# A change to a kernel

A Trainium2 kernel in Tile. Each change is traced through the code before it is run; then its result is given, and at the end why.

## The inputs

From the reference program:

~~~python
D_MODEL = 1024
BATCH = 1
SEQ = 1024
DEPTH = 1
ML_H = 4
ML_HD = D_MODEL // 8
ML_W = ML_H * ML_HD
ML_CONV = 4
ML_CHUNK = 64
ATT_H = 8
ATT_KV = 2
ATT_HD = 64
ATT_W = ATT_H * ATT_HD
WINDOW = 128
ATT_BLOCK = WINDOW
ROPE_THETA = 10000.0
MIX_W = ML_W + ATT_W
IN_COLS = 4 * ML_W + 2 * ML_H + ATT_W + 2 * ATT_KV * ATT_HD
D_FF = 2816
FFN_CONV = 3
N_MOD = 6
RMS_EPS = 1e-6
kernel_name = "hybrid_mlstm_swa_convffn_layer"
_drawn_inputs = setup_inputs
def setup_inputs(seed: int = 0) -> dict:
    key = jax.random.key(seed)
    ks = jax.random.split(key, 24)
    f32 = jnp.float32
    nrm = lambda k, shp, s: jax.random.normal(k, shp, f32) * s
    gain = lambda k, shp: 1.0 + 0.05 * jax.random.normal(k, shp, f32)
    L = DEPTH
    f_bias = jnp.linspace(3.0, 6.0, ML_H, dtype=f32)[None, :] + nrm(ks[7], (L, ML_H), 0.1)
    return {
        "x": nrm(ks[0], (BATCH, SEQ, D_MODEL), 1.0),
        "c": nrm(ks[1], (BATCH, D_MODEL), 1.0),
        "w_ada": nrm(ks[2], (L, D_MODEL, N_MOD * D_MODEL), 0.5 * D_MODEL ** -0.5),
        "b_ada": nrm(ks[3], (L, N_MOD * D_MODEL), 0.02),
        "pre_mix_g": gain(ks[4], (L, D_MODEL)),
        "w_in": nrm(ks[5], (L, D_MODEL, IN_COLS), D_MODEL ** -0.5),
        "ml_conv_w": nrm(ks[6], (L, ML_CONV, 2 * ML_W), ML_CONV ** -0.5),
        "ml_conv_b": nrm(ks[8], (L, 2 * ML_W), 0.02),
        "ml_i_b": nrm(ks[9], (L, ML_H), 0.1),
        "ml_f_b": f_bias,
        "ml_norm_g": gain(ks[10], (L, ML_H, ML_HD)),
        "attn_sinks": nrm(ks[11], (L, ATT_H), 1.0),
        "attn_norm_g": gain(ks[12], (L, ATT_W)),
        "w_out": nrm(ks[13], (L, MIX_W, D_MODEL), MIX_W ** -0.5),
        "post_mix_g": gain(ks[14], (L, D_MODEL)),
        "pre_ffn_g": gain(ks[15], (L, D_MODEL)),
        "w_up": nrm(ks[16], (L, D_MODEL, 2 * D_FF), D_MODEL ** -0.5),
        "ffn_conv_w": nrm(ks[17], (L, FFN_CONV, 2 * D_FF), FFN_CONV ** -0.5),
        "ffn_conv_b": nrm(ks[18], (L, 2 * D_FF), 0.02),
        "w_down": nrm(ks[19], (L, D_FF, D_MODEL), D_FF ** -0.5),
        "post_ffn_g": gain(ks[20], (L, D_MODEL)),
    }
def setup_inputs(seed=0):
    import zlib
    import numpy as np
    out = dict(_drawn_inputs(seed))
    spreads = {}
    factors = {'pre_mix_g': 3.941,
     'ml_conv_b': 64.0,
     'ml_i_b': 200.0,
     'ml_norm_g': 7.908,
     'attn_sinks': 22.9,
     'attn_norm_g': 4.366,
     'post_mix_g': 4.058,
     'pre_ffn_g': 2.942,
     'ffn_conv_b': 7.449,
     'post_ffn_g': 4.208}
    for name, (base, spread) in spreads.items():
        noise = np.random.default_rng([zlib.crc32(name.encode()), seed]).standard_normal(out[name].shape)
        drawn = base * np.exp(spread * noise) if base else spread * noise
        out[name] = __import__('jax').numpy.asarray(drawn.astype(out[name].dtype))
    for name, factor in factors.items():
        out[name] = (out[name] * factor).astype(out[name].dtype)
    return out
~~~

## The kernel

This version passes the check below. Parts that the changes do not touch are left out, as marked.

~~~python
import math
from contextlib import ExitStack
import numpy as np
import concourse.bass as bass
import concourse.tile as tile
from concourse import mybir
from concourse._compat import with_exitstack
F32 = mybir.dt.float32
F32R = mybir.dt.float32r
AF = mybir.ActivationFunctionType
ALU = mybir.AluOpType
AX = mybir.AxisListType
PSUM = bass.MemoryType.PSUM
DRAM = bass.MemoryType.DRAM
P = 128
D = 1024
S = 1024
NB = S // P
KD = D // P
ML_H = 4
HD = 128
ATT_H = 8
DFF = 2816
NFF = DFF // P
EPS = 1e-6
NEG = -1e30
C_BADA = 0
C_PREMIX = C_BADA + 48
C_PREFFN = C_PREMIX + 8
C_POSTMIX = C_PREFFN + 8
C_POSTFFN = C_POSTMIX + 8
C_MIXG = C_POSTFFN + 8
C_MLCW = C_MIXG + 8
C_MLCB = C_MLCW + 32
C_FCW = C_MLCB + 8
C_FCB = C_FCW + 3 * 2 * NFF
NCOL = C_FCB + 2 * NFF
K_ID = 0
K_COS = K_ID + 128
K_SIN = K_COS + 256
NCONST = K_SIN + 256
VG = 264
VW = HD + 2
ATT0 = ML_H * VW
MIXC = ATT0 + 512
@with_exitstack
def layer_kernel(
    ctx: ExitStack,
    tc: tile.TileContext,
    x: bass.AP,
    xt: bass.AP,
    w_ada: bass.AP,
    c: bass.AP,
    w_vg: bass.AP,
    w_in: bass.AP,
    w_out: bass.AP,
    w_up: bass.AP,
    w_down: bass.AP,
    cols: bass.AP,
    rows: bass.AP,
    consts: bass.AP,
    out: bass.AP,
    dbg=None,
):
    nc = tc.nc
    V, A, G, T = nc.vector, nc.scalar, nc.gpsimd, nc.tensor
    def f(ap):
        return ap.bitcast(F32)
    def bc(ap, axis, shape):
        return ap.unsqueeze(axis).to_broadcast(shape)
    def split(hi, lo, src, eng=V):
        return A.copy(hi, src), eng.tensor_tensor(lo, src, f(hi), op=ALU.subtract)
    def mm3(ps, lh, ll, rh, rl, first, last):
        T.matmul(ps, lh, rh, start=first, stop=False)
        T.matmul(ps, lh, rl, start=False, stop=False)
        return T.matmul(ps, ll, rh, start=False, stop=last)
    def rstd_of(dst, ssq, n):
        G.tensor_scalar(dst, ssq, 1.0 / n, EPS, op0=ALU.mult, op1=ALU.add)
        G.tensor_tensor(dst, dst, neghalf[:, : dst.shape[1]], op=ALU.pow)
    cp = ctx.enter_context(tc.tile_pool(name="const", bufs=1))
    drp = ctx.enter_context(tc.tile_pool(name="scratch", bufs=1, space=DRAM))
    ident = cp.tile([P, P], F32, name="ident")
    cv = cp.tile([P, NCOL], F32, name="cv")
    rw = cp.tile([P, 16], F32, name="rw")
    ones = cp.tile([P, P], F32, name="ones")
    neghalf = cp.tile([P, 8], F32, name="neghalf")
    mod = cp.tile([P, 48], F32, name="mod")
    gains = cp.tile([P, 4, 8], F32, name="gains")
    nsink = cp.tile([P, 8], F32, name="nsink")
    g_mix, g_ffn, p_mix, p_ffn = (gains[:, i, :] for i in range(4))
    g_dram = drp.tile([2, D], F32, name="g_dram")
    u_dram = drp.tile([2, 32, P], F32, name="u_dram")
    x1_dram = drp.tile([S, D], F32, name="x1_dram")
    hp = ctx.enter_context(tc.tile_pool(name="hT", bufs=1))
    mixp = ctx.enter_context(tc.tile_pool(name="mix", bufs=1))
    wp = ctx.enter_context(tc.tile_pool(name="w", bufs=1))
    px = ctx.enter_context(tc.tile_pool(name="psum_x", bufs=1, space=PSUM))
    adap = tc.alloc_tile_pool(name="ada", bufs=1, side="right")
    py = tc.alloc_tile_pool(name="psum_y", bufs=1, space=PSUM)
    mm = lambda name: px.tile([P, 512], F32, tag="mm", bufs=2, name=name)
    pB = lambda name: px.tile([P, 512], F32, tag="B", bufs=2, name=name)
    pA = lambda name: py.tile([P, 512], F32, tag="A", bufs=2, name=name)
    pC = lambda name: py.tile([P, 512], F32, tag="C", bufs=2, name=name)
    def block_tile(b, name):
        return mixp.tile([P, MIXC], F32, tag=f"mix{b}", name=name)
    def transposed_pair(i, name):
        return tuple(hp.tile([P, KD, 512], F32R, tag=f"{part}{i}", name=f"{name}{part}{i}") for part in ("hi", "lo"))
    def w_raw(name):
        return wp.tile([P, 4 * VG], F32, tag="raw", bufs=3, name=name)
    def w_pair(name):
        return tuple(wp.tile([P, 4 * VG], F32R, tag=part, bufs=3, name=f"{name}{part}") for part in ("hi", "lo"))
    rests = {}
    def w_unit(src, w, name, engs=(V,), dst=None):
        raw = w_raw(f"{name}raw")
        nc.sync.dma_start(raw[:, :w], src)
        hi, lo = (dst or w_pair)(name)
        n = w // len(engs)
        for i, eng in enumerate(engs):
            s = slice(i * n, (i + 1) * n)
            rests[name] = split(hi[:, s], lo[:, s], raw[:, s], eng)[1]
        return hi, lo
    cb = adap.tile([P, D], F32, name="cb")
    ubk = adap.tile([P, 4 + S], F32, name="ubk")
    yp = tc.alloc_tile_pool(name="first_qk", bufs=1, side="right")
    ap0 = tc.alloc_tile_pool(name="start", bufs=1, side="right")
    xT = ap0.tile([P, KD, S], F32, name="xT")
    ch8, th8 = (ap0.tile([KD, P], F32, name=n) for n in ("ch8", "th8"))
    eps = ap0.tile([P, 1], F32, name="eps")
    V.memset(ones, 1.0)
    V.memset(neghalf, -0.5)
    V.memset(eps, EPS)
    def ada_load(j, w):
        nc.sync.dma_start(w, w_ada[j * P : (j + 1) * P, :])
        return w
    def ada_sum(j, w):
        return V.scalar_tensor_tensor(w, w, 0.5, cb, op0=ALU.mult, op1=ALU.mult, accum_out=mod[:, j : j + 1])
    def behind(dma, mm_):
        tc.add_manual_dep(dma.ins, mm_.ins.name, mybir.DependencyInfo(mybir.DependencyClass.Sync, mybir.DependencyReason.DATA), reason="load in step")
    def order(later, earlier):
        tc.add_manual_dep(later.ins, earlier.ins.name, mybir.DependencyInfo(mybir.DependencyClass.NoSync, mybir.DependencyReason.DATA), reason="order")
    def mod_shift(part, k0, k1):
        s = slice(8 * part + k0, 8 * part + k1)
        V.tensor_tensor(mod[:, s], mod[:, s], cv[:, C_BADA + 8 * part + k0 : C_BADA + 8 * part + k1], op=ALU.add)
    def mod_gain(dst, part, base, k0, k1, plus):
        mod_shift(part, k0, k1)
        V.scalar_tensor_tensor(
            dst[:, k0:k1], mod[:, 8 * part + k0 : 8 * part + k1], plus,
            cv[:, base + k0 : base + k1], op0=ALU.add, op1=ALU.mult,
        )
    units = []
    NU = 22
    def ensure(n):
        while len(units) < min(n, NU):
            u = len(units)
            if u in (4, 5):
                units.append(w_unit(w_vg[u - 4], 4 * VG, f"w{u}"))
            else:
                units.append(w_unit(w_in[u if u < 4 else u - 2], 1024, f"w{u}"))
    front = tc.manual_schedule()
    front.__enter__()
    hT = [transposed_pair(i, "hT") for i in range(2)]
    ssq = cp.tile([P, NB], F32, name="ssq")
    rst = cp.tile([P, NB], F32, name="rst")
    gb = cp.tile([P, KD], F32, name="gb")
    sqs = [block_tile(i, f"sq{i}")[:, :D] for i in (0, 1, 3)]
    acc = block_tile(2, "acc")[:, :D]
    def x_load(k):
        nc.sync.dma_start(xT[:, k, :], xt[k * P : (k + 1) * P, :])
    def ada_tile(k, i, j):
        if k % 4 == 0:
            return ap0.tile([P, D], F32, tag=f"w{i}", name=f"ada{j}")
        return block_tile((4, 6, 0)[k % 4 - 1] + i, f"ada{j}")[:, :D]
    adas = {}
    def ada_pair(k, which=(0, 1)):
        for i in which:
            j = (8 + k, k)[i]
            adas[j] = ada_load(j, ada_tile(k, i, j))
    first = []
    def first_load(u, i):
        if len(first) <= u:
            raw = w_raw(f"w{u}raw")
            units.append(w_pair(f"w{u}"))
            first.append((raw, *units[u]))
        c = slice(512 * i, 512 * (i + 1))
        nc.sync.dma_start(first[u][0][:, c], w_in[u][:, c])
    def first_split(u, i):
        raw, hi, lo = (t[:, 512 * i : 512 * (i + 1)] for t in first[u])
        return lambda: A.copy(hi, raw), lambda: V.tensor_tensor(lo, raw, f(hi), op=ALU.subtract)
    nc.scalar.dma_start(ch8, c.rearrange("o (k m) -> (o k) m", k=KD))
    x_load(0)
    nc.sync.dma_start(ident, consts[:, K_ID : K_ID + P])
    for k in range(1, KD):
        x_load(k)
    ada_pair(0, (0,))
    nc.sync.dma_start(cv, cols)
    ada_pair(0, (1,))
    first_load(0, 0)
    ada_pair(1, (0,))
    first_load(1, 0)
    ada_pair(1, (1,))
    first_load(0, 1)
    first_load(1, 1)
    ada_pair(2)
    nc.sync.dma_start(rw, rows.to_broadcast([P, 16]))
    def shift_gain(k):
        c = slice(k, k + 1)
        V.tensor_tensor(mod[:, c], mod[:, c], cv[:, C_BADA + k : C_BADA + k + 1], op=ALU.add)
        V.scalar_tensor_tensor(g_mix[:, c], mod[:, 8 + k : 9 + k], cv[:, C_PREMIX + k : C_PREMIX + k + 1], gb[:, c], op0=ALU.mult, op1=ALU.add)
    halves_ = [slice(512 * t, 512 * (t + 1)) for t in range(2)]
    def h_scale(k, ts, r):
        V.scalar_tensor_tensor(xT[:, k, ts], xT[:, k, ts], g_mix[:, k : k + 1], r, op0=ALU.mult, op1=ALU.mult)
    def h_part(k, t):
        hk = xT[:, k, halves_[t]]
        hi, lo = (part[:, k, :] for part in hT[t])
        sh = mod[:, k : k + 1]
        return (
            lambda: A.activation(hi, hk, AF.Identity, bias=sh),
            lambda: V.scalar_tensor_tensor(lo, hk, sh, f(hi), op0=ALU.add, op1=ALU.subtract),
        )
    def x_square(k, ts):
        A.activation((acc if k == 0 else sqs[k % 3])[:, ts], xT[:, k, ts], AF.Square)
    def x_add(k, ts):
        V.tensor_tensor(acc[:, ts], acc[:, ts], sqs[k % 3][:, ts], op=ALU.add)
    whole = slice(0, S)
    warm = pC("warm")
    x_square(0, whole)
    A.activation(th8, ch8, AF.Tanh, scale=0.5)
    V.scalar_tensor_tensor(ch8, th8, 1.0, ch8, op0=ALU.add, op1=ALU.mult)
    cbs = []
    for h in range(2):
        cbs.append((mm, pB)[h](f"cb{h}"))
        for i in range(4):
            k = 4 * h + i
            T.matmul(cbs[h][:, i * P : (i + 1) * P], ident[:KD, k : k + 1].to_broadcast([KD, P]), ch8, start=True, stop=True)
    for i in range(13):
        T.matmul(warm[:, :P], ones, ones, start=True, stop=True)
    x_square(1, whole)
    x_add(1, whole)
    for k in range(2, KD - 1):
        x_square(k, whole)
        x_add(k, whole)
        if k in (3, 4):
            h = k - 3
            A.copy(cb[:, 512 * h : 512 * (h + 1)], cbs[h])
    k = KD - 1
    for t in range(2):
        x_square(k, halves_[t])
    for t in range(2):
        x_add(k, halves_[t])
        pss = pA(f"ss{t}")
        bs = slice(4 * t, 4 * t + 4)
        for b in range(4 * t, 4 * t + 4):
            T.matmul(pss[:, b : b + 1], acc[:, b * P : (b + 1) * P], ones[:, 0:1], start=True, stop=True)
        A.activation(rst[:, bs], pss[:, bs], AF.Identity, bias=eps, scale=1.0 / D)
        G.tensor_tensor(rst[:, bs], rst[:, bs], neghalf[:, bs], op=ALU.pow)
    ada_pair(3)
    rbc = block_tile(3, "rbc")[:, :D]
    rbs = [p("rb") for p in (mm, pB)]
    for b in range(NB):
        T.matmul(rbs[b // 4][:, b % 4 * P : (b % 4 + 1) * P], rst[:, b : b + 1].to_broadcast([P, P]), ident, start=True, stop=True)
    for i in range(5):
        T.matmul(warm[:, :P], ones, ones, start=True, stop=True)
    V.scalar_tensor_tensor(gb, cv[:, C_BADA + 8 : C_BADA + 16], 1.0, cv[:, C_PREMIX : C_PREMIX + 8], op0=ALU.add, op1=ALU.mult)
    def ada_sums(k):
        for j in (8 + k, k):
            ada_sum(j, adas[j])
            yield
        shift_gain(k)
    for _ in ada_sums(0):
        pass
    second_sums = ada_sums(1)
    next(second_sums)
    w0, w1 = first_split(0, 0), first_split(1, 0)
    w0[0]()
    h0, h1 = h_part(0, 0), h_part(0, 1)
    h_scale(0, halves_[0], rbs[0])
    h0[0]()
    w0[1]()
    h0[1]()
    A.copy(rbc[:, :512], rbs[0])
    w1[0]()
    w1[1]()
    h_scale(0, halves_[1], rbs[1])
    h1[0]()
    h1[1]()
    A.copy(rbc[:, 512:], rbs[1])
    for _ in second_sums:
        pass
    def h_chunk(k):
        if k and k + 3 < KD:
            ada_pair(k + 3)
        sums = ada_sums(k + 2) if k + 2 < KD else iter(())
        if k + 1 < KD:
            h_scale(k + 1, whole, rbc)
            for t in range(2):
                cast, rest = h_part(k + 1, t)
                cast()
                next(sums, None)
                rest()
        next(sums, None)
        if k == 0:
            for u in range(2):
                for do in first_split(u, 1):
                    do()
        ensure({1: 3, 3: 4}.get(k, 0))
    ada_left = list(range(16, 48))
    def ada_bg(pool, after=None):
        j = ada_left.pop(0)
        did = ada_sum(j, ada_load(j, pool.tile([P, D], F32, tag="w", bufs=2, name=f"ada{j}")))
        if after is not None:
            order(did, after)
    ends = {}
    def token_group(u, n, evac):
        (h0, l0), (h1, l1) = units[u], units[u + 1]
        uh = [h0[:, : 4 * n].rearrange("p (k n) -> p k n", k=4), h1[:, : 4 * n].rearrange("p (k n) -> p k n", k=4)]
        ul = [l0[:, : 4 * n].rearrange("p (k n) -> p k n", k=4), l1[:, : 4 * n].rearrange("p (k n) -> p k n", k=4)]
        pairs = [(b, h) for p in (0, NB - 2) for h in range(2) for b in (p, p + 1)]
        todo = pairs[:4] + [(b, h) for b in range(2, NB - 2) for h in range(2)] + pairs[4:]
        tiles = {}
        for b, h in todo:
            hi, lo = hT[b // 4]
            ts = slice((b % 4) * P, (b % 4 + 1) * P)
            if b not in tiles:
                tiles[b] = mm(f"tg{u}_{b}")
            ps = tiles[b]
            for k in range(4 * h, 4 * h + 4):
                ends[u, b] = mm3(ps[:, :n], hi[:, k, ts], lo[:, k, ts], uh[h][:, k % 4, :], ul[h][:, k % 4, :], k == 0, k == KD - 1)
            if h:
                evac(b, ps)
    pkv = [p(f"kv{i}") for i in range(2) for p in (pA, pC)]
    pv = [p(f"v{i}") for i in range(2) for p in (mm, pB)]
    def passes(k):
        if k == 0:
            return [(n, b) for t in range(2) for n in range(2) for b in range(4 * t, 4 * t + 4)]
        return [(n, b) for n in ((0, 1) if k < KD - 1 else (1, 0)) for b in range(NB)]
    for k in range(KD):
        h_chunk(k)
        for n, b in passes(k):
                hi, lo = hT[b // 4]
                ts = slice((b % 4) * P, (b % 4 + 1) * P)
                uh, ul = (part[:, (k % 4) * 256 : (k % 4 + 1) * 256] for part in units[2 * (k // 4) + n])
                ps = (pkv, pv)[n][b // 2][:, 256 * (b % 2) : 256 * (b % 2 + 1)]
                mm3(ps, hi[:, k, ts], lo[:, k, ts], uh, ul, k == 0 and b % 2 == 0, k == KD - 1 and b % 2 == 1)
    V.tensor_scalar(nsink, rw[:, 8:16], -1.0, None, op0=ALU.mult)
    front.__exit__(None, None, None)
    ap0.release()
    mix = [block_tile(b, f"mix{b}") for b in range(NB)]
    vscale = 0.25 / math.sqrt(HD)
    def mix_v(b):
        return mix[b][:, :ATT0].rearrange("p (h v) -> p h v", h=ML_H)
    def mix_chunk(b, k):
        return mix_v(b)[:, k, :HD] if k < ML_H else mix[b][:, ATT0 + (k - ML_H) * P : ATT0 + (k - ML_H + 1) * P]
    ap_ = tc.alloc_tile_pool(name="att", bufs=1, side="right")
    khi = ap_.tile([P, S], F32R, name="khi")
    klo = ap_.tile([P, S], F32R, name="klo")
    vat = ap_.tile([P, NB, 2, 65], F32, name="vat")
    G.memset(vat[:, :, :, 64:65], 1.0)
    trig = ap_.tile([P, 2, NB, 32], F32, name="trig")
    nc.scalar.dma_start(trig.rearrange("p t b f -> p (t b f)"), consts[:, K_COS:])
    cos, sin = trig[:, 0], trig[:, 1]
    gates = cp.tile([P, 64], F32, name="gates")
    def rope(dst, src, b, nh):
        cb_ = cos[:, b, :].unsqueeze(1).unsqueeze(1).to_broadcast([P, nh, 2, 32])
        sb_ = sin[:, b, :].unsqueeze(1).to_broadcast([P, nh, 32])
        ta = ap_.tile([P, 256], F32, tag="ra", bufs=2, name=f"ra{b}_{nh}")
        tb = ap_.tile([P, 256], F32, tag="rb", bufs=2, name=f"rb{b}_{nh}")
        ta = ta[:, : nh * 64].rearrange("p (h t f) -> p h t f", h=nh, t=2)
        tb = tb[:, : nh * 64].rearrange("p (h t f) -> p h t f", h=nh, t=2)
        V.tensor_tensor(ta, src, cb_, op=ALU.mult)
        V.tensor_tensor(tb[:, :, 0, :], src[:, :, 1, :], sb_, op=ALU.mult)
        V.tensor_tensor(tb[:, :, 1, :], src[:, :, 0, :], sb_, op=ALU.mult)
        G.tensor_tensor(dst[:, :, 0, :], ta[:, :, 0, :], tb[:, :, 0, :], op=ALU.subtract)
        G.tensor_tensor(dst[:, :, 1, :], ta[:, :, 1, :], tb[:, :, 1, :], op=ALU.add)
    krs = {}
    def k_turn(b):
        ps = pkv[b // 2][:, 256 * (b % 2) : 256 * (b % 2 + 1)]
        kr = krs[b] = ap_.tile([P, 256], F32, tag="qr", bufs=2, name=f"kr{b}")
        rope(kr[:, :P].rearrange("p (h t f) -> p h t f", h=2, t=2),
             ps[:, :P].rearrange("p (h t f) -> p h t f", h=2, t=2), b, 2)
        A.copy(vat[:, b, :, :64], ps[:, P : 2 * P].rearrange("p (v d) -> p v d", v=2))
    def k_split(b):
        pk = pB(f"pk{b}")
        T.transpose(pk[:, :P], krs[b][:, :P], ident)
        ts = slice(b * P, (b + 1) * P)
        split(khi[:, ts], klo[:, ts], pk[:, :P])
    later = ap_.tile([P, P], F32, name="later")
    G.memset(later, 1.0)
    G.affine_select(later, later, pattern=[[1, P]], compare_op=ALU.is_ge, fill=0.0, base=-1, channel_multiplier=-1)
    rsta = cp.tile([P, NB], F32, name="rsta")
    marks = []
    def att_front(gi, b, ps):
        qr = ap_.tile([P, 256], F32, tag="qr", bufs=2, name=f"qr{gi}_{b}")
        rope(qr.rearrange("p (h t f) -> p h t f", h=4, t=2),
             ps[:, :256].rearrange("p (h t f) -> p h t f", h=4, t=2), b, 4)
        pq = pB(f"pq{gi}_{b}")
        for i in range(2):
            T.transpose(pq[:, i * P : (i + 1) * P], qr[:, i * P : (i + 1) * P], ident)
        qhi = ap_.tile([P, 256], F32R, tag="qhi", bufs=2, name=f"qhi{gi}_{b}")
        qlo = ap_.tile([P, 256], F32R, tag="qlo", bufs=2, name=f"qlo{gi}_{b}")
        A.activation(qhi, pq[:, :256], AF.Copy, scale=0.125)
        marks.append(V.scalar_tensor_tensor(qlo, pq[:, :256], 0.125, f(qhi), op0=ALU.mult, op1=ALU.subtract))
        ngm = ap_.tile([P, 4], F32, tag="ngm", bufs=3, name=f"ngm{gi}_{b}")
        mx = ap_.tile([P, 4], F32, tag="mx", bufs=3, name=f"mx{gi}_{b}")
        es = ap_.tile([P, 4], F32, tag="es", bufs=4, name=f"es{gi}_{b}")
        sinks = rw[:, 8:16].rearrange("p (v j) -> p j v", v=2)[:, 2 * gi : 2 * gi + 2, :]
        nsk = nsink.rearrange("p (v j) -> p j v", v=2)[:, 2 * gi : 2 * gi + 2, :]
        sm = ap_.tile([P, 4, P], F32, tag="sm", bufs=4, name=f"sm{gi}_{b}")
        kn = P if b == 0 else 2 * P
        ks = slice((b + 1) * P - kn, (b + 1) * P)
        pss = [pA(f"s{gi}_{b}_{v}")[:, : 2 * kn].rearrange("p (j k) -> p j k", j=2) for v in range(2)]
        for i in range(2):
            for n, (qt, kt) in enumerate(((qhi, khi), (qhi, klo), (qlo, khi))):
                for v in range(2):
                    r = slice(64 * v, 64 * v + 64)
                    T.matmul(pss[v][:, i, :], qt[r, i * P : (i + 1) * P], kt[r, ks], start=n == 0, stop=n == 2)
        smv = sm.rearrange("p (j v) k -> p v j k", v=2)
        for v in range(2):
            si = smv[:, v]
            if b == 0:
                A.copy(si, pss[v])
                G.affine_select(si, si, pattern=[[0, 2], [-1, P]], compare_op=ALU.is_ge, fill=NEG, base=0, channel_multiplier=1)
            else:
                A.copy(si, pss[v][:, :, P:])
                V.copy_predicated(si, bc(later.bitcast(mybir.dt.uint32), 1, [P, 2, P]), pss[v][:, :, :P])
        V.tensor_reduce(mx, sm, axis=AX.X, op=ALU.max)
        V.scalar_tensor_tensor(ngm.rearrange("p (j v) -> p j v", v=2), mx.rearrange("p (j v) -> p j v", v=2), -1.0, nsk, op0=ALU.mult, op1=ALU.min)
        for i in range(4):
            A.activation(sm[:, i, :], sm[:, i, :], AF.Exp, bias=ngm[:, i : i + 1])
        V.tensor_tensor(es.rearrange("p (j v) -> p j v", v=2), ngm.rearrange("p (j v) -> p j v", v=2), sinks, op=ALU.add)
        A.activation(es, es, AF.Exp)
        return sm, es
    def att_back(gi, b, sm, den):
        pt = pB(f"pt{gi}_{b}").rearrange("p (a b) -> p a b", a=4)
        for i in range(4):
            T.transpose(pt[:, i, :], sm[:, i, :], ident)
        pT = ap_.tile([P, 4, P], F32, tag="pT", bufs=4, name=f"pT{gi}_{b}")
        A.copy(pT, pt)
        pTs = [(pT, vat[:, max(b - 1, 0)])]
        if b:
            pN = ap_.tile([P, 4, P], F32, tag="pT", bufs=4, name=f"pN{gi}_{b}")
            G.affine_select(pN, pT, pattern=[[0, 4], [1, P]], compare_op=ALU.is_ge, fill=0.0, base=0, channel_multiplier=-1)
            G.affine_select(pT, pT, pattern=[[0, 4], [-1, P]], compare_op=ALU.is_ge, fill=0.0, base=-1, channel_multiplier=1)
            pTs.insert(0, (pN, vat[:, b]))
        po = pC(f"po{gi}_{b}")[:, :260].rearrange("p (j v d) -> p j v d", j=2, v=2)
        for i in range(4):
            for n, (pt_, va) in enumerate(pTs):
                T.matmul(po[:, i // 2, i % 2, :], pt_[:, i, :], va[:, i % 2, :], start=n == 0, stop=n == len(pTs) - 1)
        V.tensor_tensor(den.rearrange("p (j v) -> p j v", v=2), den.rearrange("p (j v) -> p j v", v=2), po[:, :, :, 64], op=ALU.add)
        V.reciprocal(den, den)
        V.tensor_tensor(
            mix[b][:, ATT0:].rearrange("p (v g j d) -> p g v j d", v=2, g=2, j=2)[:, gi],
            po.rearrange("p j v d -> p v j d")[:, :, :, :64],
            bc(den.rearrange("p (j v) -> p v j", v=2), 3, [P, 2, 2, 64]),
            op=ALU.mult,
        )
        if gi == 1:
            sq = ap_.tile([P, 4, P], F32, tag="sm", bufs=4, name=f"asq{b}")
            A.activation(sq.rearrange("p a b -> p (a b)"), mix[b][:, ATT0:], AF.Square, accum_out=ssq[:, b : b + 1])
            rstd_of(rsta[:, b : b + 1], ssq[:, b : b + 1], 512)
            G.tensor_scalar(mix[b][:, ATT0:], mix[b][:, ATT0:], rsta[:, b : b + 1], 0.0, op0=ALU.mult, op1=ALU.add)
    def v_evac(b, p, ps):
        A.activation(mix_v(b)[:, 2 * p : 2 * p + 2, :HD], ps.rearrange("p (h v) -> p h v", h=2), AF.Copy, scale=vscale)
    second = tc.manual_schedule(engines={mybir.EngineType.DVE})
    second.__enter__()
    ensure(6)
    for b in range(NB):
        v_evac(b, 1, pv[b // 2][:, 256 * (b % 2) : 256 * (b % 2 + 1)])
    def v_gates(b, ps):
        v_evac(b, 0, ps[:, :256])
        A.copy(gates.rearrange("p (g b) -> p g b", g=8)[:, :, b], ps[:, 256:264])
        if b + 2 < NB:
            k_turn(b + 2)
        k_split(b)
        if b == 6:
            ensure(8)
        ada_bg(ap_)
        if b == 3:
            ensure(7)
    for b in range(NB):
        G.memset(mix_v(b)[:, :, HD : HD + 1], vscale)
    k_turn(0)
    k_turn(1)
    token_group(4, VG, v_gates)
    V.tensor_tensor(gates.rearrange("p (g b) -> p g b", g=8), gates.rearrange("p (g b) -> p g b", g=8), bc(rw[:, 0:8], 2, [P, 8, NB]), op=ALU.add)
    ensure(8)
    second.__exit__(None, None, None)
    rows_ = []
    def att_group(u, gi):
        pending = []
        def ev(b, ps):
            pending.append((gi, b, *att_front(gi, b, ps)))
            for _ in range(1 + gi):
                ada_bg(ap_, marks[-1])
            if len(pending) > 2:
                att_back(*pending.pop(0))
            if gi == 1 and b == 3:
                rows_.extend(gates_rows())
            if gi == 1 and b == 7:
                gates_columns(*rows_)
        token_group(u, 256, ev)
# ... lines 501 to 503 left out
    gcol = cp.tile([P, 4, 32], F32, name="gcol")
    gt_ = yp.tile([P, D], F32, tag="yk", name="gate_rows")
    R = 32
# ... lines 507 to 513 left out
    A.activation(tA, tA, AF.Exp)
    V.tensor_scalar(tB, tA, 2.0, None, op0=ALU.add)
    V.reciprocal(tB, tB)
    V.tensor_tensor(tA, tA, tB, op=ALU.mult)
    V.tensor_tensor(tB, tA, tA, op=ALU.mult)
    V.tensor_scalar(tC, tB, 1.0 / 17.0, None, op0=ALU.mult)
    for n in (15, 13, 11, 9, 7, 5, 3):
        V.scalar_tensor_tensor(tC, tC, 1.0 / n, tB, op0=ALU.add, op1=ALU.mult)
    V.scalar_tensor_tensor(tC, tC, 1.0, tA, op0=ALU.add, op1=ALU.mult)
    V.tensor_scalar(tA, gf_, 0.0, None, op0=ALU.min)
    V.scalar_tensor_tensor(tC, tC, -2.0, tA, op0=ALU.mult, op1=ALU.add)
    def gates_rows():
        pg = pC("pg")
        order(T.transpose(pg[:32, 0:P], gi_, ident), ends[8, 3])
        T.transpose(pg[:32, P : 2 * P], tC, ident)
# ... lines 529 to 535 left out
        V.tensor_copy(arow, pg[:R, P : 2 * P])
        V.tensor_tensor_scan(brow, ones[:R, :], arow, 0.0, op0=ALU.mult, op1=ALU.add)
        V.tensor_tensor(arow, irow, brow, op=ALU.subtract)
        V.tensor_tensor_scan(crow, arow, arow, NEG, op0=ALU.max, op1=ALU.max)
# ... lines 540 to 568 left out
    def gates_columns(arow, frow, wrow, t1, t2, t3, mprev):
        pg2 = pC("pg2")
        for i, r in enumerate((arow, frow, wrow)):
            turned = T.transpose(pg2[:, 32 * i : 32 * i + 32], r, ident[:R, :R])
            if i == 0:
                order(turned, ends[8, 7])
        V.tensor_scalar(t2, ident[:R, :R], t1[:, 0:1], None, op0=ALU.mult)
        T.matmul(pg2[:, 96:128], ones[:R, :], t2, start=True, stop=True)
        V.tensor_copy(gcol, pg2[:, 0:128].rearrange("p (a b) -> p a b", a=4))
    a_c, fl_c, ws_c, dec_c = (gcol[:, i, :] for i in range(4))
# ... lines 579 to 582 left out
    lp = tc.alloc_tile_pool(name="ml", bufs=1, side="right")
    def conv_chunk(u, ch, name):
# ... lines 585 to 588 left out
        if kind == "q":
            ub = wp.tile([P, 4 + S], F32, tag="ub", bufs=1, name=f"ub{name}")
        else:
            ub = ubk if h % 2 == 0 else lp.tile([P, 4 + S], F32, tag="ubk", name=f"ub{name}")
# ... lines 593 to 598 left out
        y = (yp, lp)[h % 2].tile([P, S], F32, tag=f"y{kind}", name=f"y{name}")
# ... lines 600 to 607 left out
    def ml_head(h, q, k):
        ub = lp.tile([P, 2, NB, P], F32, tag="U", bufs=2, name=f"U{h}")
# ... lines 610 to 614 left out
        sums = lp.tile([P, 8], F32, tag="sums", bufs=2, name=f"sums{h}")
        tmp = lp.tile([P, 8], F32, tag="mtmp", bufs=2, name=f"mtmp{h}")
        Cst = None
        for g in range(2):
            cs = slice(8 * h + 4 * g, 8 * h + 4 * g + 4)
            us, es = (ub[:, i, 4 * g : 4 * g + 4, :] for i in range(2))
            dm = lp.tile([P, 4, P], F32, tag="dm", bufs=2, name=f"dm{h}_{g}")
# ... lines 622 to 624 left out
            qw = lp.tile([P, 4, P], F32, tag="qw", bufs=2, name=f"qw{h}_{g}")
# ... lines 626 to 632 left out
            sq = lp.tile([P, 4, P], F32, tag="sq", bufs=2, name=f"sq{h}_{g}")
            V.tensor_tensor(sq, pS.rearrange("p (a b) -> p a b", a=4), dm, op=ALU.mult)
            kw = lp.tile([P, 4, P], F32, tag="kw", bufs=2, name=f"kw{h}_{g}")
            V.tensor_tensor(kw, pK.rearrange("p (a b) -> p a b", a=4), bc(ws_c[:, cs], 2, [P, 4, P]), op=ALU.mult)
            for i in range(4):
                b = 4 * g + i
                v = mix_v(b)[:, h, : HD + 1]
                tot = pC(f"tot{h}_{b}")
                T.matmul(tot[:, : HD + 1], sq[:, i, :], v, start=True, stop=b == 0)
                if b > 0:
                    T.matmul(tot[:, : HD + 1], qw[:, i, :], Cst, start=False, stop=True)
                if b < NB - 1:
                    st = pB(f"st{h}_{b}")
                    T.matmul(st[:, : HD + 1], kw[:, i, :], v, start=True, stop=True)
                    Cn = lp.tile([P, 130], F32, tag="C", bufs=3, name=f"C{h}_{b}")
# ... lines 648 to 655 left out
                jk = lp.tile([P, P], F32, tag="jk", bufs=1, name=f"jk{h}_{b}")
                A.activation(jk, tot[:, :HD], AF.Square, accum_out=sums[:, b : b + 1])
            gs = slice(4 * g, 4 * g + 4)
            tm, sm = tmp[:, gs], sums[:, gs]
            V.tensor_tensor(tm, tm, fl_c[:, cs], op=ALU.max)
            V.reciprocal(tm, tm)
# ... lines 662 to 667 left out
    def o_group(u, p):
        def ev(b, ps):
            g3 = ps[:, :256].rearrange("p (h v) -> p h v", h=2)
            A.activation(g3, g3, AF.Tanh, scale=0.5)
            ms = mix_v(b)[:, 2 * p : 2 * p + 2, :HD]
            V.scalar_tensor_tensor(ms, g3, 1.0, ms, op0=ALU.add, op1=ALU.mult)
        token_group(u, 256, ev)
# ... lines 675 to 687 left out
    op = tc.alloc_tile_pool(name="wout", bufs=1, side="right")
# ... lines 689 to 694 left out
    prow = op.tile([8, 2, P], F32, name="prow")
# ... lines 696 to 700 left out
    def row_broadcast(i, name, after=None):
        t = wp.tile([P, 4 + S], F32, tag="ub", name=name)[:, :D]
        dma = nc.sync.dma_start(t, g_dram[i : i + 1, :].to_broadcast([P, D]))
        if after is not None:
            behind(dma, after)
        return t
# ... lines 707 to 711 left out
    for k in range(KD):
        raw = w_raw(f"woraw{k}")
        nc.sync.dma_start(raw[:, :D], w_out[k * P : (k + 1) * P, :])
        wo.append([op.tile([P, D], F32R, name=f"wo{part}{k}") for part in ("hi", "lo")])
        split(*wo[k], raw[:, :D], G if k % 2 == 0 else V)
    o_group(u + 2, 1)
    py = tc.alloc_tile_pool(name="psum_z", bufs=1, space=PSUM)
    pU = lambda name: py.tile([P, D], F32, tag="u", bufs=2, name=name)
    halves = [slice(512 * h, 512 * (h + 1)) for h in range(2)]
    ssb = cp.tile([P, 2, NB], F32, name="ssb")
    rsb = cp.tile([P, 2, NB], F32, name="rsb")
    def pair_tile(pool, tag, name):
        return pool.tile([P, 2, 4, 512], F32R, tag=tag, name=name)
    A11, A12 = pair_tile(hp, "hi0", "A11"), pair_tile(hp, "lo0", "A12")
    F = [hp.tile([P, KD, 512], F32, tag=tag, name=f"F{i}") for i, tag in enumerate(("hi1", "lo1"))]
# ... lines 727 to 739 left out
    EARLY = 4
# ... lines 741 to 745 left out
    def w_slot(n, name):
# ... lines 747 to 750 left out
        else:
            i = (n - 2 * EARLY - 5) % 7
            if i in (1, 3, 5, 6):
                if "l" not in wslots:
                    wslots["l"] = hp.tile([P, 4, 2, 512], F32R, tag="lo1", name="wl")
                return wslots["l"][:, (1, 3, 5, 6).index(i)]
            tag = "hi"
        return wp.tile([P, 4 * VG], F32R, tag=tag, bufs=3, name=name)[:, :D].rearrange("p (a b) -> p a b", a=2)
    def up_raw(j, v, when=0):
        if (j, v, when) not in raws:
            raws[j, v, when] = w_raw(f"fu{j}_{v}_{when}")[:, :D]
            nc.sync.dma_start(raws[j, v, when], w_up[2 * j + v])
        return raws[j, v, when]
    def up_tees(j):
        if j not in tees:
            g, v = up_raw(j, 0), up_raw(j, 1)
            t12, t34 = (mixp.tile([P, MIXC], F32, tag=f"mix{3 + i}", name=f"T{j}_{i}") for i in range(2))
            t = [t12[:, :512], t12[:, 512:D], t34[:, :512], t34[:, 512:D]]
            b11, b21, b12, b22 = g[:, :512], g[:, 512:], v[:, :512], v[:, 512:]
            V.tensor_tensor(t[0], b12, b11, op=ALU.subtract)
            V.tensor_tensor(t[1], b22, t[0], op=ALU.subtract)
            V.tensor_tensor(t[2], b22, b12, op=ALU.subtract)
            V.tensor_tensor(t[3], b21, t[1], op=ALU.subtract)
            tees[j] = t
        return tees[j]
# ... lines 776 to 790 left out
    def half_tiles(tag, name):
        t = mixp.tile([P, MIXC], F32, tag=tag, name=name)
        return t[:, :512], t[:, 512:D]
    PAIR = (("mix1", "mix2"), ("mix5", "mix6"), ("mix3", "mix4"), ("mix1", "mix2"))
    def pair_sums(b):
        ts = slice(b * P, (b + 1) * P)
        f11, f12, f21, f22 = F[0][:, :4, ts], F[0][:, 4:, ts], F[1][:, :4, ts], F[1][:, 4:, ts]
        s1, s2, s3, s4 = (t.rearrange("p (a b) -> p a b", a=4) for i in PAIR[b] for t in half_tiles(i, f"s{i}_{b}"))
        V.tensor_tensor(s1, f21, f22, op=ALU.add)
        V.tensor_tensor(s2, s1, f11, op=ALU.subtract)
        V.tensor_tensor(s3, f11, f21, op=ALU.subtract)
        V.tensor_tensor(s4, f12, s2, op=ALU.subtract)
        return s1, s2, s3, s4
    def rstd(dst, ssq):
        V.tensor_scalar(dst, ssq, 1.0 / D, EPS, op0=ALU.mult, op1=ALU.add)
        G.tensor_tensor(dst, dst, neghalf[:, :1], op=ALU.pow)
    sums = []
    mts = [mix_t(0)]
    for b in range(NB):
# ... lines 810 to 831 left out
        t = block_tile(m, f"tn{b}")[:, :D]
        V.tensor_scalar(t, xb, rsb[:, 1, b : b + 1], None, op0=ALU.mult)
        ts = slice((b % 4) * P, (b % 4 + 1) * P)
        for h in range(2):
# ... lines 836 to 849 left out
        if 4 <= b < 7:
            sums.append(pair_sums(b - 4))
    op.release()
    py.release()
    pd = tc.alloc_tile_pool(name="psum_d", bufs=1, space=PSUM)
    pD = lambda name: pd.tile([P, 512], F32, tag="d", bufs=4, name=name)
    sp = tc.alloc_tile_pool(name="sums", bufs=1, side="right")
    S1, S2, S3, S4 = (pair_tile(sp, f"S{i}", f"S{i}") for i in (1, 2, 3, 4))
    def pair_split(b):
        ts = slice(b * P, (b + 1) * P)
        for s, dst in zip(sums[b], (S1, S2, S3, S4)):
            cast, rest = split(dst[:, 0, :, ts], dst[:, 1, :, ts], s)
            if b == 0:
                order(cast, splits[2 * EARLY - 1][0])
                order(rest, splits[2 * EARLY - 1][1])
    left = {1: A11, 2: A12, 3: S4, 5: S1, 6: S2, 7: S3}
    hist = []
    def up_product(ps, j, i, first, last):
        fensure(flat.index((j, i)) + 6)
        w, a = wq[j, i], left[i]
        for k in range(4):
            ks = slice(k * P, (k + 1) * P)
            st, en = first and k == 0, last and k == 3
            T.matmul(ps, w[:, 0, ks], a[:, 0, k, :], start=st, stop=False, skip_group_check=True)
            T.matmul(ps, w[:, 0, ks], a[:, 1, k, :], start=False, stop=False, skip_group_check=True)
            ends = T.matmul(ps, w[:, 1, ks], a[:, 0, k, :], start=False, stop=en, skip_group_check=True)
        hist.append(ends)
    def conv3(src, ch, t):
        w = lambda i: cv[:, C_FCW + 3 * ch + i : C_FCW + 3 * ch + i + 1]
        A.activation(t, src, AF.Identity, bias=cv[:, C_FCB + ch : C_FCB + ch + 1], scale=w(2))
        for tap in (1, 0):
            sh = 2 - tap
            V.scalar_tensor_tensor(t[:, sh:], src[:, : S - sh], w(tap), t[:, sh:], op0=ALU.mult, op1=ALU.add)
    NP = 11
    a_dram = drp.tile([7, NP, P, 512], F32, name="a_dram")
    PLANE = {1: 0, 7: 1, 2: 2, 4: 3, 5: 4, 6: 5, 3: 6}
    aT = {}
    def ff_tile(tag, name):
        pool, kw = (wp, dict(bufs=1)) if tag == "ub" else (wp, dict(bufs=3)) if tag == "lo" else (mixp, {})
        n = {"ub": 4 + S, "lo": 4 * VG}.get(tag, MIXC)
        return pool.tile([P, n], F32, tag=tag, name=name, **kw)[:, :D]
    gate_c = {}
    def up_early(j):
        ps = pB(f"e{j}")
        ug = ff_tile(("mix0", "ub", "lo", "lo")[j], f"ug{j}")
        up_product(ps, j, 1, True, True)
        A.copy(ug[:, 512:], ps)
        up_product(ps, j, 2, False, True)
        A.copy(ug[:, :512], ps)
        gate_c[j] = ug
# ... lines 900 to 946 left out
    for b in range(3):
        pair_split(b)
    sums.append(pair_sums(3))
    pair_split(3)
    left[4] = pair_tile(hp, "hi1", "A22")
# ... lines 952 to 956 left out
    dp = tc.alloc_tile_pool(name="down", bufs=1, side="right")
    STREAM = AHEAD = 5
    rb = {}
    HOME = {5: "hi0", 6: "hi0", 7: "lo0", 8: "lo0", 0: "hi1", 1: "hi1"}
    def resident(r):
        if r not in rb:
            if r in HOME:
                mates = [q for q in HOME if HOME[q] == HOME[r]]
                t = hp.tile([P, 2, 4, 512], F32, tag=HOME[r], name=f"rb{r}")
                rb.update({q: t[:, n] for n, q in enumerate(mates)})
            else:
                rb[r] = dp.tile([P, 4, 512], F32, name=f"rb{r}")
        return rb[r]
    def w_quarter(dst, r, q):
        c = 2 * r + q // 2
        behind(nc.sync.dma_start(dst, w_down[c * P : (c + 1) * P, halves[q % 2]]), hist[-9 if len(uq) < 2 else -6 if len(uq) < AHEAD else -1])
    units = [(i, r) for i in (1, 2, 6, 5, 7, 3, 4) for r in range(NP)]
    uq, araw = {}, {}
    def d_slot(name):
        n = len(uq) * 2 + (name[0] == "B")
        i = n % 10
        if i >= 6:
            return wslots["l"][:, i - 6]
        return wp.tile([P, 4 * VG], F32R, tag=("hi", "lo")[i % 2], bufs=3, name=name)[:, :D].rearrange("p (a b) -> p a b", a=2)
# ... lines 981 to 1018 left out
    def densure(n):
        for at in range(len(uq), min(n, len(units))):
            i, r = units[at]
            a, w = d_source(i, r)
            pair = []
            for part, src in (("A", a), ("B", w)):
                t = d_slot(f"{part}{i}_{r}")
                split(t[:, 0], t[:, 1], src)
                pair.append(t)
            uq[i, r] = pair
    def d_unit(ps, i, r, first, last, tbs):
        a, w = uq[i, r]
        for tb in tbs:
            ts = slice(tb * P, (tb + 1) * P)
            T.matmul(ps[tb], a[:, 0, ts], w[:, 0], start=first and r == 0, stop=False, skip_group_check=True)
            T.matmul(ps[tb], a[:, 0, ts], w[:, 1], start=False, stop=False, skip_group_check=True)
            ends = T.matmul(ps[tb], a[:, 1, ts], w[:, 0], start=False, stop=last and r == NP - 1, skip_group_check=True)
        hist.append(ends)
    def d_product(ps, i, first, n=NP):
        for r in range(n):
            densure(units.index((i, r)) + AHEAD)
            d_unit(ps, i, r, first, True, range(4))
    def d_banks(name):
        return [mm(f"{name}0"), pB(f"{name}1")] + [pD(f"{name}{i}") for i in (2, 3)]
    in_order = tc.manual_schedule(engines={mybir.EngineType.DVE})
    in_order.__enter__()
    X = d_banks("dx")
# ... lines 1046 to 1049 left out
    Z = d_banks("dz")
    d_product(Z, 2, True)
    y0 = [dp.tile([P, D], F32, name=f"y0_{tb}") for tb in range(4)]
    c22 = [dp.tile([P, 512], F32, name=f"c22_{tb}") for tb in range(4)]
    for tb in range(4):
        V.tensor_tensor(y0[tb][:, :512], sn[tb], Z[tb], op=ALU.add)
    Y = Z
# ... lines 1057 to 1066 left out
    for tb in range(4):
        V.tensor_tensor(c22[tb], s5[tb], X[tb], op=ALU.add)
        A.activation(s5[tb], c22[tb], AF.Square, accum_out=ssb[:, 1, 4 + tb : 5 + tb])
        V.tensor_scalar(ssb[:, 1, 4 + tb : 5 + tb], ssb[:, 1, 4 + tb : 5 + tb], D * EPS, None, op0=ALU.add)
        V.tensor_tensor(c22[tb], c22[tb], g2b[:, 512:], op=ALU.mult)
        x1s.append(ff_tile(f"mix{4 + tb}", f"x1_{tb}"))
        behind(nc.sync.dma_start(x1s[tb], x1_dram[tb * P : (tb + 1) * P, :]), hist[-1])
    d_product(Y, 3, False)
    for tb in range(4):
        V.tensor_tensor(y0[tb][:, 512:], sn[tb], Y[tb], op=ALU.add)
    in_order.__exit__(None, None, None)
    TAIL = 4
    d_product(X, 4, False, NP - TAIL)
# ... lines 1080 to 1111 left out
def _constants():
    k = np.zeros((P, NCONST), np.float32)
    k[:, K_ID : K_ID + P] = np.eye(P, dtype=np.float32)
    half = 32
    inv = (10000.0 ** (-np.arange(half) / half)).astype(np.float32)
    ang = np.arange(S, dtype=np.float32)[:, None] * inv[None, :]
    for base, fn in ((K_COS, np.cos), (K_SIN, np.sin)):
        t = fn(ang.astype(np.float64)).astype(np.float32).reshape(NB, P, half)
        k[:, base : base + NB * half] = t.transpose(1, 0, 2).reshape(P, NB * half)
    return k
def _columns(v):
    return v.reshape(-1, P).T
def _layout(inputs):
# ... lines 1125 to 1132 left out
    pair = [half_units(np.concatenate([ka, va], axis=1)), half_units(vm[:, 256:])]
    parts = [w[i : i + 1] for i in range(2) for w in pair]
    parts += [half_units(qa[:, :256]), half_units(qa[:, 256:])]
    for h in range(ML_H):
        parts.append(chunk_unit(qk[:, 128 * h : 128 * h + 128]))
        parts.append(chunk_unit(qk[:, 512 + 128 * h : 512 + 128 * h + 128]))
    for p in range(2):
        parts.append(half_units(om[:, 256 * p : 256 * p + 256]))
    w_up = g["w_up"][0].reshape(KD, P, 2, NFF, P).transpose(3, 2, 1, 0, 4).reshape(2 * NFF, P, D)
    cv = np.concatenate(
# ... lines 1143 to 1156 left out
    )
    rows = np.concatenate([g["ml_i_b"][0], g["ml_f_b"][0], g["attn_sinks"][0]])[None, :]
    return {
        "x": g["x"].reshape(S, D),
# ... lines 1161 to 1163 left out
        "w_vg": w_vg,
        "w_in": np.concatenate(parts, axis=0),
        "w_out": g["w_out"][0],
        "w_up": w_up,
# ... lines 1168 to 1172 left out
def kernel(**inputs):
# ... lines 1174 to 1177 left out
    for name, a in _layout(inputs).items():
        a = np.ascontiguousarray(a)
        arrays[f"in_{name}_dram"] = a
        args.append(nc.dram_tensor(f"in_{name}_dram", a.shape, mybir.dt.from_np(a.dtype), kind="ExternalInput").ap())
    args.append(nc.dram_tensor("out_dram", (S, D), F32, kind="ExternalOutput").ap())
# ... lines 1183 to 1187 left out
~~~

## The check

Each version is built for the chip and then run in the instruction-level simulator with its race detector on. The run must end, and the outputs must be finite and agree with the reference within bounds. A version can fail by a data race, a semaphore race, a deadlock, NaN or inf, wrong values, a read of memory that it has not written, or a refusal by the build. The simulator fills memory that was never written with NaN and refuses most reads of bytes that still belong to an earlier tile. Tile gives a tile its slot at its first write; tiles of one tag take their slots in the order in which the code first writes them, while other ready work may be reordered; a deadlock over slots is found when the kernel is built.

## Change 1, to the kernel above

~~~diff
--- before.py
+++ after.py
@@ -292,12 +292,14 @@
         sums = ada_sums(k + 2) if k + 2 < KD else iter(())
         if k + 1 < KD:
             h_scale(k + 1, whole, rbc)
-            for t in range(2):
-                cast, rest = h_part(k + 1, t)
+            parts = [h_part(k + 1, t) for t in range(2)]
+            for cast, _ in parts:
                 cast()
-                next(sums, None)
+            next(sums, None)
+            for _, rest in parts:
                 rest()
-        next(sums, None)
+        for _ in sums:
+            pass
         if k == 0:
             for u in range(2):
                 for do in first_split(u, 1):
~~~

### Trace

1. The diff has one hunk, inside `h_chunk(k)`.
 - The `for t in range(2)` loop becomes a list `parts` holding both `h_part(k + 1, t)` pairs, then a loop of casts, one `next(sums, None)`, and a loop of rests.
 - The closing `next(sums, None)` becomes `for _ in sums: pass`.
 - Buffers touched: `xT[:, k+1]`, `hT[0]` and `hT[1]` hi/lo, `mod`, `g_mix` and the `ada` tiles. No pool tag, shape, PSUM bank or explicit semaphore changes.

2. Does the generator still yield every sum and the gain? `ada_sums(k)` does `ada_sum(j, adas[j])` and `yield` for j = 8+k, then k, and then runs `shift_gain(k)` after the second yield.
 - Before: three `next` calls gave sum 8+k, sum k, and the gain.
 - After: one `next` gives the first sum. The `for` resumes to the second sum, resumes again to `shift_gain`, and ends.
 - Trip k=0: sums for columns 10 and 2, then `shift_gain(2)`. Trip k=3: columns 13 and 5, gain 5. Trip k=5: columns 15 and 7, gain 7.
 - k=6: `k + 2 < KD` is false, so `iter(())` gives nothing, and `next(sums, None)` returns None. k=7: the `if` is skipped and the drain is empty.
 The set of instructions is therefore identical; only their order moves.

3. Do the closures bind correctly when both are built before either runs? `h_part` is a function, so `hk`, `hi`, `lo` and `sh` are local to each call. The lambdas for t=0 keep `halves_[0]` and `hT[0]`; those for t=1 keep the other half. Binding the result to `parts` hides no name that `h_chunk` uses, and `_` is local as well. The loop unpacks `cast, _` and `_, rest` in the order returned. No late-binding mix-up arises.

4. New order per engine at k=0.
 - ACT: cast(t=0), cast(t=1), adjacent as before on that engine. ACT had no other work between them.
 - DVE: `h_scale(1, whole, rbc)`, sum 10, rest t=0, rest t=1, sum 2, `shift_gain(2)`. Before: h_scale, sum 10, rest 0, sum 2, rest 1, gain.
 The only exchange is rest 1 with sum 2. Rest 1 reads `xT[:, 1, 512:]`, `mod[:, 1:2]` and hi, and writes `hT[1]` lo. Sum 2 reads and writes the ada tile, reads `cb`, and writes `mod[:, 2:3]`. The bytes are disjoint, so the exchange changes no value.

5. Is each rest after its cast? `V.scalar_tensor_tensor(lo, hk, sh, f(hi), ...)` reads hi written by `A.activation(hi, hk, ...)`. Both casts are traced before either rest, so the read-after-write is seen and a cross-engine wait is generated. Operands stay in SBUF and all start at partition 0, so the Vector quadrant hazard the Trainium skill describes does not arise.

6. Is the gain ready when scaled? `h_scale(k+1)` reads `g_mix[:, k+1]`. At k=0 that is column 1, from `for _ in second_sums` before the loop. At k=3, column 4 comes from `shift_gain(4)` drained in `h_chunk(2)`. At k=6, column 7 comes from `h_chunk(5)`. `sh` reads `mod[:, k+1]`, shifted by the same call. All writes precede the reads.

7. Can the ordered schedule form a cycle? `ada_pair(k + 3)` is traced at the top of the chunk. At k=1 it loads pair 4 into tags `w0`/`w1`, whose earlier pair 0 was summed before the loop. At k=2 pair 5 takes mix4/mix5 from pair 1, summed before the loop. At k=4 pair 7 takes mix0/mix1 from pair 3, summed in `h_chunk(1)`. Each of these slots has its last reader before the loop or in an earlier chunk, so the drain moving later inside a chunk blocks no load. Sum 2 now sits behind rest 1, which waits only on cast 1, which waits on `h_scale`, earlier on DVE. ACT casts wait on no later DVE work. The graph stays acyclic.

8. What follows the hunk? At k=0 `first_split(u, 1)` and at k=1,3 `ensure` run after the drain, as they did after the third `next`. The matmuls of chunk k read `hT[:, k]`, completed one chunk earlier. Slots of `raw`, `hi` and `lo` are first written in the old order.

9. Weighing: no fault was found. The riskiest point is whether `shift_gain(k + 2)` still runs before `h_scale` of the next chunk; `for _ in sums: pass` closes it by exhausting the generator. Arithmetic per element is unchanged. The forecast is a pass.

Verdict before the run: it passes the check (chance of passing: 97 in 100).

### Result

The version passed the check.

## Why change 1 passed

A near version read memory that it had not written, or went out of bounds:

~~~text
RuntimeError: Attempt to read data for sbuf tensor gains_66 (id: 12) accessed memory that's uninitialized
~~~

From that version to this one:

~~~diff
--- before.py
+++ after.py
@@ -223,4 +223,5 @@
         V.tensor_tensor(acc[:, ts], acc[:, ts], sqs[k % 3][:, ts], op=ALU.add)
     whole = slice(0, S)
+    warm = pC("warm")
     x_square(0, whole)
     A.activation(th8, ch8, AF.Tanh, scale=0.5)
@@ -232,4 +233,6 @@
             k = 4 * h + i
             T.matmul(cbs[h][:, i * P : (i + 1) * P], ident[:KD, k : k + 1].to_broadcast([KD, P]), ch8, start=True, stop=True)
+    for i in range(13):
+        T.matmul(warm[:, :P], ones, ones, start=True, stop=True)
     x_square(1, whole)
     x_add(1, whole)
@@ -256,4 +259,6 @@
     for b in range(NB):
         T.matmul(rbs[b // 4][:, b % 4 * P : (b % 4 + 1) * P], rst[:, b : b + 1].to_broadcast([P, P]), ident, start=True, stop=True)
+    for i in range(5):
+        T.matmul(warm[:, :P], ones, ones, start=True, stop=True)
     V.scalar_tensor_tensor(gb, cv[:, C_BADA + 8 : C_BADA + 16], 1.0, cv[:, C_PREMIX : C_PREMIX + 8], op0=ALU.add, op1=ALU.mult)
     def ada_sums(k):
@@ -294,5 +299,6 @@
             for _, rest in parts:
                 rest()
-        next(sums, None)
+        for _ in sums:
+            pass
         if k == 0:
             for u in range(2):
~~~

`ada_sums(k)` suspends after each of its two `yield`s, and `shift_gain(k)` runs only on a third resumption. The change leaves one `next(sums, None)` in the branch, so the tail must resume twice more. `for _ in sums: pass` does so: at k=0 it gives the sum for column 2, then `shift_gain(2)`, which writes `g_mix[:, 2:3]` before `h_chunk(1)` reads it in `h_scale(2, whole, rbc)`.

The near version ended with a single `next(sums, None)`. That made two resumptions per chunk, so both sums ran and `shift_gain(k + 2)` never did. Columns 0 and 1 were still written, by the two `for` loops before `h_chunk`. Column 2 was not, and `g_mix` is slice 0 of `gains`, the tensor named in "sbuf tensor gains_66 ... uninitialized". The message does not name the reader. It is likely the `h_scale` of `h_chunk(1)`, the first read of an unwritten gain column.

The deciding rule comes from the code: code after a generator's last `yield` needs one resumption more than there are yields. The rest is a harmless exchange, since each cast still precedes its rest, and sum k+2 and the second rest touch different bytes.

On a chip. No chip run of this version is shown, and a pass in the simulator leaves that open.

The trace in hindsight. Step 2 decided it: it counted three resumptions before and after the change and followed the gain to the end of the drain. Step 6 tied those gains to their readers: column 4 from `h_chunk(2)`, column 7 from `h_chunk(5)`. The DVE order in step 4 and the slot reuse in step 7 (pair 4 in `w0`/`w1`, pair 5 in mix4/mix5, pair 7 in mix0/mix1) recount correctly. The pass settles step 7's doubt about a slot cycle at build. The near run confirms that the drain named in step 9 is the sensitive line. No step rested on left-out lines.

To carry over. When calls to `next` on an instruction-emitting generator are removed or moved, count resumptions against yields plus one, and check that whatever follows the last yield is emitted before its first reader.
